# A change to a kernel

A Trainium2 kernel in raw Bass for eight cores. Each change is traced through the code before it is run; then its result is given, and at the end why.

## The inputs

From the reference program:

~~~python
D_MODEL = 1024
BATCH = 8
SEQ = 2048
DEPTH = 2
DEC_BATCH = 128
DEC_SEQ = 4
PAST_LEN = 16384
HEAD_DIM = 64
N_HEADS = D_MODEL // 128
N_KV_HEADS = 2
Q_GROUP = N_HEADS // N_KV_HEADS
WINDOW = 128
ATTN_WIDTH = N_HEADS * HEAD_DIM
KV_WIDTH = N_KV_HEADS * HEAD_DIM
SSM_WIDTH = D_MODEL // 2
GROUP_CH = 16
SSM_GROUPS = SSM_WIDTH // GROUP_CH
SSM_STATE = 64
D_FF = 4 * D_MODEL
IN_COLS = ATTN_WIDTH + 2 * KV_WIDTH + SSM_WIDTH + 2 * D_MODEL
EPS = 1e-6
DT_MIN = 0.001
DT_MAX = 0.1
NEG_INF = -1e30
def setup_inputs(seed: int = 0) -> dict:
    key = jax.random.key(seed)
    ks = jax.random.split(key, 32)
    f32 = jnp.float32
    nrm = lambda k, shape, s: jax.random.normal(k, shape, f32) * s
    rows = min(WINDOW, PAST_LEN)
    L, G, P, GC = DEPTH, SSM_GROUPS, SSM_STATE, GROUP_CH
    n_idx = jnp.arange(P, dtype=f32)
    return {
        'x_prompt': nrm(ks[0], (BATCH, SEQ, D_MODEL), 1.0),
        'x_sample': nrm(ks[1], (DEC_BATCH, DEC_SEQ, D_MODEL), 1.0),
        'cache_k': nrm(ks[2], (L, DEC_BATCH, rows, N_KV_HEADS, HEAD_DIM), 1.0),
        'cache_v': nrm(ks[3], (L, DEC_BATCH, rows, N_KV_HEADS, HEAD_DIM), 1.0),
        'state_ssm_re': nrm(ks[4], (L, DEC_BATCH, G, P), 0.5),
        'state_ssm_im': nrm(ks[5], (L, DEC_BATCH, G, P), 0.5),
        'norm1_g': 1.0 + nrm(ks[6], (L, D_MODEL), 0.02),
        'w_in': nrm(ks[7], (L, D_MODEL, IN_COLS), D_MODEL ** -0.5),
        'b_gate': nrm(ks[8], (L, 2 * D_MODEL), 0.01),
        'q_norm_g': 1.0 + nrm(ks[9], (L, HEAD_DIM), 0.02),
        'k_norm_g': 1.0 + nrm(ks[10], (L, HEAD_DIM), 0.02),
        'attn_sinks': nrm(ks[11], (L, N_HEADS), 0.5),
        'lam_re': -0.5 + nrm(ks[12], (L, G, P), 0.01),
        'lam_im': math.pi * n_idx + nrm(ks[13], (L, G, P), 0.01),
        'log_step': jax.random.uniform(ks[14], (L, G), f32, math.log(DT_MIN), math.log(DT_MAX)),
        'b_re': nrm(ks[15], (L, G, P, GC), (2 * GC) ** -0.5),
        'b_im': nrm(ks[16], (L, G, P, GC), (2 * GC) ** -0.5),
        'c_re': nrm(ks[17], (L, G, GC, P), P ** -0.5),
        'c_im': nrm(ks[18], (L, G, GC, P), P ** -0.5),
        'd_skip': nrm(ks[19], (L, SSM_WIDTH), 1.0),
        'w_glu': nrm(ks[20], (L, SSM_WIDTH, SSM_WIDTH), SSM_WIDTH ** -0.5),
        'b_glu': nrm(ks[21], (L, SSM_WIDTH), 0.01),
        'w_attn_o': nrm(ks[22], (L, ATTN_WIDTH, D_MODEL), ATTN_WIDTH ** -0.5),
        'w_ssm_o': nrm(ks[23], (L, SSM_WIDTH, D_MODEL), SSM_WIDTH ** -0.5),
        'w_out': nrm(ks[24], (L, D_MODEL, D_MODEL), D_MODEL ** -0.5),
        'norm2_g': 1.0 + nrm(ks[25], (L, D_MODEL), 0.02),
        'w_up': nrm(ks[26], (L, D_MODEL, D_FF), D_MODEL ** -0.5),
        'w_down': nrm(ks[27], (L, D_FF, D_MODEL), D_FF ** -0.5),
    }
~~~

## The kernel

This version passes the check below. Parts that the changes do not touch are left out, as marked.

~~~python
import math
import numpy as np
from contextlib import ExitStack
import concourse.bass as bass
import concourse.mybir as mybir
from concourse.bass_utils import run_bass_kernel_spmd
F32 = mybir.dt.float32
BF16 = mybir.dt.bfloat16
I32 = mybir.dt.int32
AF = mybir.ActivationFunctionType
ALU = mybir.AluOpType
NCORES = 8
D = 1024
T = 2048
NS = 64
NT = T + NS
L = 2
EPS = 1e-6
HEAD_PERM = [0, 4, 1, 5, 2, 6, 3, 7]
TWO_PI = 2.0 * math.pi
FENCED = 5
RING = 3
GELU_SCALE = 1.5957691216057308
P_G1, P_G2, P_BG, P_QKG, P_ESK, P_ESX, P_DSK, P_BGL, P_END = 0, 16, 32, 64, 68, 76, 84, 116, 124
A_CHUNKS = [("u", 8, 512), ("kv", 8, 256), ("q", 8, 512), ("ga0", 8, 512), ("ga1", 8, 512), ("ao", 4, 1024),
            ("glu", 4, 512), ("gs0", 8, 512), ("so", 4, 1024), ("gs1", 8, 512), ("out0", 8, 512), ("out1", 8, 512)]
A_COLS = sum(k * n for _, k, n in A_CHUNKS)
A_OFF = {}
_o = 0
for _n, _k, _c in A_CHUNKS:
    A_OFF[_n] = _o
    _o += _k * _c
class Count:
    def __init__(self):
        self.v = {}
    def up(self, name, n=1):
        self.v[name] = self.v.get(name, 0) + n
        return self.v[name]
    def at(self, name):
        return self.v.get(name, 0)
class Waiter:
    def __init__(self, engine):
        self.engine = engine
        self.had = {}
    def wait_ge(self, sem, value):
        if value > self.had.get(id(sem), 0):
            self.had[id(sem)] = value
            self.engine.wait_ge(sem, value)
def bc_mid(ap2, n):
    return ap2.unsqueeze(1).to_broadcast([ap2.shape[0], n, ap2.shape[1]])
def bc_last(ap2, n):
    return ap2.unsqueeze(2).to_broadcast([ap2.shape[0], ap2.shape[1], n])
def subs_of(b):
    return [(0, 512)] if b < 3 else [(0, 256), (256, 320)]
def width_of(b):
    return 512 if b < 3 else 576
FSUBS = [(0, 0, 512), (1, 512, 512), (2, 1024, 512), (3, 1536, 288), (3, 1824, 288)]
FUNITS = [(c, s) for c in range(8) for s in range(5)]
def qk_units(b):
    ns = len(subs_of(b))
    return [("k", 0, si) for si in range(ns)] + [("q", i, si) for i in range(4) for si in range(ns)]
def block_items(b):
# ... lines 63 to 75 left out
    if b == 3:
        yield ("sav", 0, 0)
    for kind in ("ga", "ao"):
        for i in range(8):
            for si in range(ns):
# ... lines 81 to 84 left out
    for i in range(4):
        for si in range(ns):
            yield ("glu", i, si)
    if b < 3:
        yield ("ss", 2, 0)
        yield ("ss", 3, 0)
    for i in range(8):
        for kind in ("gs", "so"):
            for si in range(ns):
                yield (kind, i, si)
# ... lines 95 to 97 left out
def ffn_items():
    yield ("n2", 0, 0)
    for x in range(len(FUNITS) + 1):
        if x < len(FUNITS):
            for j in range(4):
                yield ("up", x, j)
            if x < 3:
                yield ("n2", x + 1, 0)
        if x >= 1:
            for m in range(8):
                yield ("dn", x - 1, m)
def make_plan():
    num, loads, last = {}, [], []
    count = 0
    def uses(kind, i):
        if kind in ("u", "q", "ao", "glu", "so"):
            return kind
        if kind in ("k", "v", "vs"):
            return "kv"
        if kind in ("ga", "gs", "out"):
            return kind + str(i // 4)
        return None
    for l in range(L):
# ... lines 121 to 123 left out
        for b in range(4):
            mine = {}
            for name, k, n in A_CHUNKS:
                mine[name] = len(loads)
                loads.append(("a", l, b, name, k, n))
                last.append(0)
                if name == "q" and b == 3:
                    mine["cache"] = len(loads)
                    loads.append(("cache", l, b, name, 1, 4096))
# ... lines 133 to 145 left out
        for kind, x, j in ffn_items():
# ... lines 147 to 153 left out
NUM, LOADS, LAST = make_plan()
def build_program():
    nc = bass.Bass("TRN2", target_bir_lowering=False)
    def din(name, shape, dt=F32):
        return nc.dram_tensor(name, list(shape), dt, kind="ExternalInput").ap()
    def dout(name, shape, dt=F32):
        return nc.dram_tensor(name, list(shape), dt, kind="ExternalOutput").ap()
    xt = din("xt", [128, 8, NT])
    cache_k = din("cache_k", [L, 16, 128, 128])
    cache_v = din("cache_v", [L, 16, 128, 128])
    cache_kv = din("cache_kv", [L, 128, 4096])
    st_in = din("st_in", [L, 128, 512])
    wa = din("wa", [L, 128, A_COLS])
    wf = din("wf", [L, 128, 8 * 8192])
    c_par = din("c_par", [128, P_END])
    tab_p = din("tab_p", [L, 128, 48])
    tab_b = din("tab_b", [L, 128, 1024])
    tab_c = din("tab_c", [L, 128, 1024])
    c_ident = din("c_ident", [128, 128])
    c_blk64 = din("c_blk64", [128, 128])
    c_biasp = din("c_biasp", [128, 2048])
    c_biasc = din("c_biasc", [128, 32])
    c_biasnf = din("c_biasnf", [64, 512])
    yt = dout("yt", [128, 8, NT])
    kp = dout("kp", [L, 128, 128])
    vp = dout("vp", [L, 128, 128])
    hp = dout("hp", [L, 128, 32])
    ksn = dout("ksn", [L, 128, 64])
    vsn = dout("vsn", [L, 64, 128])
    kso = dout("kso", [L, 16, 124, 128])
    vso = dout("vso", [L, 16, 124, 128])
    hs = dout("hs", [L, 128, 512])
    stack = ExitStack()
    with stack:
        def sb(name, shape, dt=F32):
            return stack.enter_context(nc.sbuf_tensor(name, list(shape), dt))
        def sem(name):
            return stack.enter_context(nc.semaphore(name))
        PSUM = stack.enter_context(nc.psum_tensor("PS", [128, 8, 512], F32))
        X = sb("X", [128, 8, NT])
        WR = [sb("wr%d" % i, [128, 4096], BF16) for i in range(RING)]
        BM = sb("BM", [128, 2, 16, 128], BF16)
        CM = sb("CM", [128, 2, 16, 128], BF16)
        TM = sb("TM", [128, 16, 128], BF16)
        PH = sb("PH", [128, 2, 16, 128], BF16)
        MAGT = sb("MAGT", [128, 16, 128])
        EB = sb("EB", [128, 8, 256], BF16)
# ... lines 201 to 207 left out
        H = sb("H", [128, 2, 16, 130], BF16)
        GE = sb("GE", [128, 2, 16])
        HC = sb("HC", [128, 2, 16])
        HM = sb("HM", [128, 2, 16])
        HT = sb("HT", [128, 2, 16])
        TS = sb("TS", [128, 26, 16])
        TKI = sb("TKI", [128, 32], I32)
        XN = sb("XN", [128, 8, 576], BF16)
        SQ = [sb("SQ%d" % i, [128, 2, 576], BF16) for i in range(2)]
        RS = sb("RS", [128, 576])
        def scope(prefix, shapes):
            st = ExitStack()
            out = {}
            for name, (shape, dt) in shapes.items():
                out[name] = st.enter_context(nc.sbuf_tensor(prefix + name, list(shape), dt))
            return st, out
        sc, A1 = scope("a_", dict(
            UY=([128, 4, 576], BF16), R2=([128, 4, 576], BF16), KT=([128, 128 + 576], BF16), VTO=([128, 5, 2, 128], BF16),
            VS=([64, 128], BF16), UP=([128, 16, 144], BF16), SQh0=([128, 512], BF16), SQh1=([128, 512], BF16),
            RSq0=([128, 512], F32), RSq1=([128, 512], F32)))
        sc2, A2 = scope("a_", dict(
            GA=([128, 8, 576], BF16), PT=([128, 2, 1024], BF16), Xc0=([128, 2, 512], BF16), Xc1=([128, 2, 512], BF16),
# ... lines 230 to 249 left out
        SG = [rb[0][:, 0:512], rb[0][:, 512:1024]]
        TX = [rb[1][:, 0:512], rb[1][:, 512:1024]]
        KF = PT[:, :, :].rearrange("p a b -> p (a b)")[:, 0:1152].bitcast(F32)
        VF = Y1[0][:, :].bitcast(F32)
        Pc = PT[:, 0, 0:512]
        Pn = PT[0:64, 0, 512:1024]
        DR = PT[:, 1, 0:512].bitcast(F32)
        sq_flat = [SQ[i][:, :, :].rearrange("p a b -> p (a b)")[:, 0:1024].bitcast(F32) for i in range(2)]
        H0 = sq_flat[0].rearrange("p (c n) -> p c n", c=2)
        HS = sq_flat[1].rearrange("p (c n) -> p c n", c=2)
# ... lines 260 to 264 left out
        PQ = UP[:, :, :].rearrange("p s j -> p (s j)")[:, 0:2048].bitcast(F32).rearrange("p (t s j) -> p t s j", t=2, s=16)
# ... lines 266 to 280 left out
        pool_up = sem("pool_up")
        w_in = [sem("w_in%d" % i) for i in range(RING)]
        mm_done = sem("mm_done")
        sq_done = sem("sq_done")
# ... lines 285 to 328 left out
        hp_out = sem("hp_out")
        ga_out = sem("ga_out")
        mixa_done = sem("mixa_done")
        glu_sig = sem("glu_sig")
        st_done = sem("st_done")
        gs_out = sem("gs_out")
        mixs_done = sem("mixs_done")
        mix_done = sem("mix_done")
        res_done = sem("res_done")
        carried = sem("carried")
        relu_done = sem("relu_done")
        hf_done = sem("hf_done")
        acc_done = sem("acc_done")
        shift_out = sem("shift_out")
        y_out = sem("y_out")
        def fence(e, n):
            e.drain().then_inc(fence_in, 1)
            e.wait_ge(fence_in, FENCED * n.up("fence"))
        def by_phase(ap2, lo, m):
            return ap2[:, 128 * lo:128 * (lo + m)].rearrange("p (d t c) -> p d t c", d=m, t=4)
        def p_col(o, l, n, i):
            return par[:, o + l * n + i:o + l * n + i + 1]
        tab_mark = {}
        def sp_program(sp):
            n, w = Count(), Waiter(sp)
            sp.dma_start(out=par[:], in_=c_par[:, :]).then_inc(par_in, 16)
            sp.dma_start(out=ident[:], in_=c_ident[:, :]).then_inc(par_in, 16)
            for b in range(4):
                c0, wd = b * 512, width_of(b)
                sp.dma_start(out=X[:, :, c0:c0 + wd], in_=xt[:, :, c0:c0 + wd]).then_inc(x_in[b], 16)
                if b == 0:
                    sp.dma_start(out=P0["biasp"][:], in_=c_biasp[:, :]).then_inc(bias_in, 16)
                    sp.dma_start(out=P0["biasc"][:], in_=c_biasc[:, :]).then_inc(bias_in, 16)
                    sp.dma_start(out=P0["biasnf"][:], in_=c_biasnf[:, :]).then_inc(bias_in, 16)
            fence(sp, n)
            for l in range(L):
                sp.dma_start(out=TS[:, 0:3, :], in_=tab_p[l].rearrange("p (a s) -> p a s", a=3)).then_inc(tab_in, 16)
                sp.dma_start(out=TB["Bi"][:], in_=tab_b[l].rearrange("p (c n) -> p c n", c=2)).then_inc(tab_in, 16)
                sp.dma_start(out=TB["Ci"][:], in_=tab_c[l].rearrange("p (c n) -> p c n", c=2)).then_inc(tab_in, 16)
                w.wait_ge(ph_step, tab_mark["ph", l])
                for b in range(4):
                    g = 4 * l + b
                    ns = len(subs_of(b))
                    w.wait_ge(u_out, n.up("u", 4 * ns))
                    for i in range(4):
                        for d in range(4):
                            sp.dma_start(out=UP[32 * d:32 * d + 32, i::4, 0:128],
                                         in_=UY[32 * i:32 * i + 32, :, 128 * d:128 * d + 128]).then_inc(up_in, 16)
                            if b == 3:
                                sp.dma_start(out=UP[32 * d:32 * d + 32, i::4, 128:144],
                                             in_=UY[32 * i:32 * i + 32, :, 512 + 16 * d:528 + 16 * d]).then_inc(up_in, 16)
                    if b == 3:
                        w.wait_ge(kf_done, 2 * (l + 1))
                        sp.dma_start(out=kp[l], in_=KF[:, 384:512]).then_inc(kf_out, 16)
                        sp.dma_start(out=ksn[l], in_=KF[:, 512:576]).then_inc(kf_out, 16)
                        w.wait_ge(vf_done, 2 * (l + 1))
                        sp.dma_start(out=vp[l], in_=VF[:, 0:128]).then_inc(vf_out, 16)
                        sp.dma_start(out=vsn[l], in_=VF[0:64, 128:256]).then_inc(vf_out, 16)
                        sp.dma_start(out=H0, in_=st_in[l].rearrange("p (c n) -> p c n", c=2)).then_inc(st_got, 16)
                    w.wait_ge(yg_done, n.up("yg", 5 if b == 3 else 4))
                    for i in range(4):
                        for d in range(4):
                            sp.dma_start(out=UY[32 * i:32 * i + 32, :, 128 * d:128 * d + 128],
                                         in_=UP[32 * d:32 * d + 32, i::4, 0:128]).then_inc(yg_in, 16)
                            if b == 3:
                                sp.dma_start(out=UY[32 * i:32 * i + 32, :, 512 + 16 * d:528 + 16 * d],
                                             in_=UP[32 * d:32 * d + 32, i::4, 128:144]).then_inc(yg_in, 16)
                    if b == 3:
                        w.wait_ge(hs_step, 8 * (l + 1))
                        sp.dma_start(out=hs[l], in_=sq_flat[1]).then_inc(hs_out, 16)
                        w.wait_ge(hc_step, tab_mark["hc", l])
                        sp.dma_start(out=hp[l].rearrange("p (c s) -> p c s", c=2), in_=HC[:, :, :]).then_inc(hp_out, 16)
                        w.wait_ge(hs_out, 16 * (l + 1))
                        w.wait_ge(hp_out, 16 * (l + 1))
                fence(sp, n)
                sp.dma_start(out=kso[l], in_=cache_k[l][:, 4:128, :]).then_inc(shift_out, 16)
                sp.dma_start(out=vso[l], in_=cache_v[l][:, 4:128, :]).then_inc(shift_out, 16)
                if l < L - 1:
                    fence(sp, n)
            for s, (blk, o, wd) in enumerate(FSUBS):
                sp.wait_ge(acc_done, 8 * (len(FUNITS) * L - 5 + s + 1))
                sp.dma_start(out=yt[:, :, o:o + wd], in_=X[:, :, o:o + wd]).then_inc(y_out, 16)
            sp.wait_ge(y_out, 16 * 5)
            sp.wait_ge(shift_out, 32 * L)
            sp.wait_ge(kf_out, 32 * L)
            sp.wait_ge(vf_out, 32 * L)
            sp.wait_ge(hs_out, 16 * L)
            sp.wait_ge(hp_out, 16 * L)
        def pe_program(pe):
            n, w = Count(), Waiter(pe)
            occ = {}
            def claim(bank):
                if bank in occ:
                    w.wait_ge(*occ[bank])
            def take():
                li = n.up("load") - 1
                w.wait_ge(w_in[li % RING], 16 * (li // RING + 1))
                return WR[li % RING]
            def group(out, pairs):
                m = len(pairs) - 1
                for i, (lh, rh) in enumerate(pairs):
                    mm = pe.matmul(out, lhsT=lh, rhs=rh, start=(i == 0), stop=(i == m))
                mm.then_inc(mm_done, 1)
                n.up("mm")
            def square_sums(piece, subs):
                w.wait_ge(sq_done, n.up("sq"))
                for si, (o, wd) in enumerate(subs):
                    if piece == 0:
                        claim(6 + si)
                    for k in range(2):
                        mm = pe.matmul(PSUM[:, 6 + si, 0:wd], lhsT=oned[:, :], rhs=SQ[piece % 2][:, k, o:o + wd],
                                       start=(piece == 0 and k == 0), stop=(piece == 3 and k == 1))
                mm.then_inc(mm_done, 1)
                n.up("mm")
# ... lines 443 to 464 left out
            def ssm_x(b, gi):
                if gi == 0:
                    w.wait_ge(up_in, n.up("up", 256 * (2 if b == 3 else 1)))
                claim(6)
                claim(7)
                for i in range(4):
                    s = 4 * gi + i
                    pe.matmul(PSUM[:, 6, i * 128:(i + 1) * 128], lhsT=BM[:, 0, s, :], rhs=UP[:, s, 0:128], start=True, stop=True)
                    mm = pe.matmul(PSUM[:, 7, i * 128:(i + 1) * 128], lhsT=BM[:, 1, s, :], rhs=UP[:, s, 0:128], start=True, stop=True)
                mm.then_inc(x_done, 1)
                occ[6] = occ[7] = (xev_done, n.up("xev"))
            def ssm_y(gi):
                bank = 6 + gi % 2
                w.wait_ge(h_done, n.up("h"))
                claim(bank)
                for i in range(4):
                    s = 4 * gi + i
                    out = PSUM[:, bank, i * 128:(i + 1) * 128]
                    pe.matmul(out, lhsT=TM[:, s, :], rhs=UP[:, s, 0:128], start=True, stop=False)
                    pe.matmul(out, lhsT=CM[:, 0, s, :], rhs=H[:, 0, s, 1:129], start=False, stop=False)
                    mm = pe.matmul(out, lhsT=CM[:, 1, s, :], rhs=H[:, 1, s, 1:129], start=False, stop=True)
                mm.then_inc(y_done, 1)
                occ[bank] = (y1_done, n.up("y1"))
            def ssm_sample():
                claim(6)
                for s in range(16):
                    for c in range(2):
                        mm = pe.matmul(PSUM[:, 6, 256 * c + 16 * s:256 * c + 16 * s + 16], lhsT=BM[:, c, s, :], rhs=UP[:, s, 128:144],
                                       start=(s == 0 and c == 0), stop=(s == 15 and c == 1))
                mm.then_inc(xs_done, 1)
                w.wait_ge(h0b_done, n.up("h0b"))
# ... lines 496 to 504 left out
            def scores(b, h, qk_base):
                i, rows = h // 2, slice(64 * (h % 2), 64 * (h % 2) + 64)
                ns = len(subs_of(b))
                w.wait_ge(qk_done, qk_base + ns * (i + 2))
# ... lines 509 to 518 left out
            def values(h):
                hp_ = h % 2
                bank = 4 + hp_
                w.wait_ge(eb_done, n.up("eb"))
                w.wait_ge(v_out, n.at("v"))
                claim(bank)
                out, Pt = PSUM[:, bank, :], PT[:, hp_, :].rearrange("p (t c) -> p t c", t=4)
                for t in (0, 2, 1):
                    pe.matmul(out[:, 128 * t:128 * t + 256], lhsT=VTO[:, 1 + t, hp_, :], rhs=Pt[:, t, :], start=(t == 0), stop=False)
                pe.matmul(out[:, 384:512], lhsT=VTO[:, 4, hp_, :], rhs=Pt[:, 3, 0:128], start=False, stop=False)
                pe.matmul(out[:, 0:128], lhsT=VTO[:, 0, hp_, :], rhs=Pt[:, 3, 128:256], start=False, stop=True).then_inc(pv_done, 1)
                occ[bank] = (at_done, n.up("at"))
            def attn_sample(l):
                CKV = take()
                CKT = CKV[:, 0:2048].rearrange("p (s j) -> p s j", s=16)
                CV = CKV[:, 2048:4096].rearrange("p (s j) -> p s j", s=16)
                claim(2)
                claim(3)
                for kv in range(2):
                    rows = slice(kv * 64, (kv + 1) * 64)
                    for sl in range(16):
                        pe.matmul(PSUM[:, 2 + kv, sl:256:16], lhsT=CKT[rows, sl, :], rhs=R2[rows, :, 512 + sl:576:16],
                                  start=True, stop=True)
                    mm = pe.matmul(PSUM[0:64, 2 + kv, 256:512], lhsT=KT[rows, 128 + 512:128 + 576], rhs=R2[rows, :, 512:576],
                                   start=True, stop=True)
                mm.then_inc(sc_done, 1)
# ... lines 545 to 547 left out
                for bank, use_ones in ((4, False), (5, True)):
                    for kv in range(2):
                        rows = slice(kv * 64, (kv + 1) * 64)
                        lh = ones[0:64, 0:64] if use_ones else VS[0:64, rows]
                        pe.matmul(PSUM[rows, bank, 0:256], lhsT=lh, rhs=Pn[:, kv * 256:(kv + 1) * 256], start=True, stop=False)
                        for sl in range(16):
                            lh2 = ones[:, 0:64] if use_ones else CV[:, sl, rows]
                            mm = pe.matmul(PSUM[rows, bank, sl:256:16], lhsT=lh2, rhs=Pc[:, kv * 256 + sl:kv * 256 + 256:16],
                                           start=False, stop=(sl == 15))
                mm.then_inc(mm_done, 1)
# ... lines 558 to 560 left out
            def block(l, b):
# ... lines 562 to 573 left out
                def stat(x):
                    o, wd = subs[units[x][2]]
                    bank = 2 + x % 2
                    w.wait_ge(sqh_done, n.up("sqh"))
                    claim(bank)
                    group(PSUM[:, bank, 0:wd], [(blk64[:, :], SQh[x % 2][:, 0:wd])])
                    occ[bank] = (rsq_ln, n.up("rsq"))
                for x, (kind, i, si) in enumerate(units):
                    o, wd = subs[si]
                    bank = (4, 5, 0, 1)[x % 4]
                    if kind == "k" and Wkv is None:
                        Wkv = take()[:, 0:2048].rearrange("p (k n) -> p k n", k=8)
                    if kind == "q" and Wq is None:
                        Wq = take()[:, :].rearrange("p (k n) -> p k n", k=8)
                    claim(bank)
# ... lines 589 to 591 left out
                    if x:
                        stat(x - 1)
                    if x == 3 * ns - 1 and b > 0:
                        ssm_x(b, 0)
                bank = (4, 5, 0, 1)[len(units) % 4]
# ... lines 597 to 625 left out
                def dense(pairs, wd, name, sm):
                    bank = d[0] % 6
                    d[0] += 1
                    claim(bank)
                    group(PSUM[:, bank, 0:wd], pairs)
                    occ[bank] = (sm, n.up(name))
# ... lines 632 to 688 left out
            def ffn(l):
                Hf = [B["H0"], B["H1"]]
                def x2(blk, k, o, wd):
                    return XN[:, k, 0:512] if blk == 0 else B["XN2"][:, k, o - 512:o - 512 + wd]
                def norm2(blk):
                    for piece in range(4):
                        square_sums(piece, subs_of(blk))
                W = {}
# ... lines 697 to 737 left out
        def act_program(act):
            n, w = Count(), Waiter(act)
            def copy(out, in_):
                return act.activation(out=out, in_=in_, func=AF.Copy)
            def sq_piece(number, blk, piece):
                c0, wd = 512 * blk, width_of(blk)
                w.wait_ge(mm_done, n.at("sums%d" % (piece % 2)))
                act.activation(out=SQ[piece % 2][:, :, 0:wd], in_=X[:, 2 * piece:2 * piece + 2, c0:c0 + wd], func=AF.Square).then_inc(sq_done, 1)
                n.v["sums%d" % (piece % 2)] = number
            def rs(num3, subs):
                w.wait_ge(mm_done, num3)
                w.wait_ge(xn_done, 8 * n.at("norms"))
                for si, (o, wd) in enumerate(subs):
                    act.activation(out=RS[:, o:o + wd], in_=PSUM[:, 6 + si, 0:wd], func=AF.Ln, bias=EPS).then_inc(rs_ln, 1)
                for si, (o, wd) in enumerate(subs):
                    w.wait_ge(rs_ln, n.up("rs_ln"))
                    act.activation(out=RS[:, o:o + wd], in_=RS[:, o:o + wd], func=AF.Exp, scale=-0.5).then_inc(rs_done, 1)
                n.up("norms")
            def tables_first(l):
                w.wait_ge(tab_in, 48 * (l + 1))
                act.activation(out=TS[:, 2, :], in_=TS[:, 2, :], func=AF.Exp).then_inc(tab_act, 1)
            def tables_trig(l):
                w.wait_ge(tab_step, tab_mark["T1", l])
                act.activation(out=TS[:, 3, :], in_=TS[:, 4, :], func=AF.Exp).then_inc(tab_act, 1)
                w.wait_ge(tab_step, tab_mark["ANG", l])
                act.activation(out=TS[:, 10:12, :], in_=TS[:, 6:8, :], func=AF.Sin).then_inc(tab_act, 1)
            def tables_bm(l):
                for c in range(2):
                    for gi in range(4):
                        x = n.up("bx")
                        w.wait_ge(bx_turned, x)
                        copy(BM[:, c, 4 * gi:4 * gi + 4, :], PSUM[:, 7 - (4 * c + gi) % 2, :].rearrange("p (s j) -> p s j", s=4)).then_inc(bm_out, 1)
            def block(l, b):
# ... lines 771 to 773 left out
                if b > 0:
                    w.wait_ge(st_done, n.at("glu"))
                for i in range(4):
                    for si, (o, wd) in enumerate(subs):
# ... lines 778 to 783 left out
                def square(x):
                    kind, i, si = units[x]
                    o, wd = subs[si]
                    w.wait_ge(mm_done, num(kind, i, si))
                    if x >= 2:
                        w.wait_ge(mm_done, num("st", x - 2))
                    act.activation(out=SQh[x % 2][:, 0:wd], in_=PSUM[:, (4, 5, 0, 1)[x % 4], 0:wd], func=AF.Square).then_inc(sqh_done, 1)
                def root(x):
                    o, wd = subs[units[x][2]]
                    w.wait_ge(mm_done, num("st", x))
                    i = n.up("rsq")
                    if x >= 2:
                        w.wait_ge(qk_done, i - 2)
                    elif b > 0:
                        w.wait_ge(mix_done, n.at("mix"))
                    act.activation(out=RSq[x % 2][:, 0:wd], in_=PSUM[:, 2 + x % 2, 0:wd], func=AF.Ln, bias=EPS).then_inc(rsq_ln, 1)
                    w.wait_ge(rsq_ln, i)
                    act.activation(out=RSq[x % 2][:, 0:wd], in_=RSq[x % 2][:, 0:wd], func=AF.Exp, scale=-0.5).then_inc(rsq_done, 1)
                def states(gi):
                    w.wait_ge(x_done, n.up("x"))
                    if gi >= 2:
                        w.wait_ge(h_done, 4 * g + gi - 1)
                    elif g > 0:
                        w.wait_ge(h_done, 4 * g)
                    copy(Xc[gi % 2][:, :, :], PSUM[:, 6:8, :]).then_inc(xev_done, 1)
# ... lines 809 to 836 left out
                def exps(h):
                    w.wait_ge(s_done, n.up("s"))
                    if h >= 2:
                        w.wait_ge(pv_done, 8 * g + h - 1)
                    elif g > 0:
                        w.wait_ge(pv_done, 8 * g)
                    if b == 3 and h == 0:
                        w.wait_ge(kf_out, 32 * (l + 1))
                        w.wait_ge(qk_done, n.at("rsq"))
                    act.activation(out=PT[:, h % 2, :], in_=PSUM[:, 2:4, :].rearrange("p a c -> p (a c)"), func=AF.Exp).then_inc(exp_done, 1)
                def denominators(i):
                    w.wait_ge(pv_done, 8 * g + 2 * i + 2)
                    if i >= 2:
                        w.wait_ge(at_done, 8 * g + 2 * (i - 1))
                    else:
                        w.wait_ge(qk_done, n.at("rsq"))
                    LD = RSq[i % 2]
                    c = P_ESX + 4 * l + i
                    act.activation(out=LD[0:64, :], in_=PSUM[64:128, 4, :], func=AF.Ln, bias=par[64:128, c:c + 1])
                    act.activation(out=LD[64:128, :], in_=PSUM[0:64, 5, :], func=AF.Ln, bias=par[0:64, c:c + 1]).then_inc(den_ln, 1)
                    w.wait_ge(den_ln, n.up("den"))
                    act.activation(out=LD[:, :], in_=LD[:, :], func=AF.Exp, scale=-1.0).then_inc(den_done, 1)
# ... lines 859 to 870 left out
                def gelu(wd):
                    i = n.up("gel")
                    w.wait_ge(gel_step, 3 * i)
                    T = T1[(i - 1) % 2]
                    act.activation(out=T[:, 0:wd], in_=T[:, 0:wd], func=AF.Sigmoid, scale=GELU_SCALE).then_inc(gelu_sig, 1)
# ... lines 876 to 899 left out
                for i in range(4):
                    for si, (o, wd) in enumerate(subs):
                        x = n.up("glu")
                        w.wait_ge(mm_done, num("glu", i, si))
                        if x - base > 2:
                            w.wait_ge(st_done, x - 2)
# ... lines 906 to 914 left out
                for i in range(8):
                    for si, (o, wd) in enumerate(subs):
# ... lines 917 to 920 left out
                        else:
                            w.wait_ge(st_done, n.at("glu"))
                        act.activation(out=SG[x % 2][:, 0:wd], in_=PSUM[:, d % 6, 0:wd], func=AF.Sigmoid,
                                       bias=p_col(P_BG, l, 16, 8 + i)).then_inc(gs_out, 1)
# ... lines 925 to 930 left out
                def squares(blk, lo):
                    for piece in (lo, lo + 1):
                        sq_piece(NUM[l, 9, "n2", blk, piece], blk, piece)
# ... lines 934 to 974 left out
        def dve_program(dve):
            n, w = Count(), Waiter(dve)
            def tt(out, a, b, o):
                return dve.tensor_tensor(out=out, in0=a, in1=b, op=o)
            def stt(out, a, s, b, o0, o1):
                return dve.scalar_tensor_tensor(out=out, in0=a, scalar=s, in1=b, op0=o0, op1=o1)
            def norm(dst, blk, gcol):
                c0, wd = 512 * blk, width_of(blk)
                w.wait_ge(rs_done, n.up("rs", len(subs_of(blk))))
                for k in range(8):
                    stt(dst(k), X[:, k, c0:c0 + wd], par[:, gcol + k:gcol + k + 1], RS[:, 0:wd], ALU.mult, ALU.mult).then_inc(xn_done, 1)
            def then(inst, mark=None):
                x = n.up("tab")
                inst.then_inc(tab_step, 1)
                if mark is not None:
                    tab_mark[mark] = x
                dve.wait_ge(tab_step, x)
            def T_(out, a, b, o, mark=None):
                then(tt(out, a, b, o), mark)
            def S_(out, a, s1, o1, mark=None):
                then(dve.tensor_scalar(out=out, in0=a, scalar1=s1, scalar2=None, op0=o1), mark)
            def C_(out, a, mark=None):
                then(dve.tensor_copy(out=out, in_=a), mark)
            LR, LI, LS, MG, T1_, T2_ = (TS[:, i, :] for i in (0, 1, 2, 3, 4, 5))
            ANG = TS[:, 6:8, :]
            KFt = TS[:, 8:10, :]
            SN, CS = TS[:, 10, :], TS[:, 11, :]
            CR, CI, T3_ = TS[:, 12, :], TS[:, 13, :], TS[:, 14, :]
            AP = {(c, k): TS[:, 15 + 2 * (k - 1) + c, :] for k in range(1, 5) for c in range(2)}
            MAG4, P4c, P4s = TS[:, 23, :], TS[:, 24, :], TS[:, 25, :]
            M1 = TS[:, 12:14, :]
            KI = TKI[:, :].rearrange("p (a s) -> p a s", a=2)
# ... lines 1007 to 1055 left out
            def sv(ap2):
                return ap2.rearrange("p (s c) -> p s c", s=16)
# ... lines 1058 to 1063 left out
                def cmul(outr, outi, ar, ai, br, bi, mark=None):
                    T_(q1, ar, br, ALU.mult)
                    T_(q2, ai, bi, ALU.mult)
                    T_(outr, q1, q2, ALU.subtract)
                    T_(q1, ar, bi, ALU.mult)
                    T_(q2, ai, br, ALU.mult)
                    T_(outi, q1, q2, ALU.add, mark)
# ... lines 1071 to 1091 left out
            def tables_t(l):
                w.wait_ge(k_lag, l + 1)
                kl = PSUM[:, 7, :].rearrange("p (s c) -> p s c", s=16)
                for d0 in range(4):
                    for k in range(4 - d0):
                        d1 = d0 + k
                        q_ = 3 - k
                        C_(TM[32 * d0:32 * d0 + 32, :, 32 * d1:32 * d1 + 32], kl[32 * q_:32 * q_ + 32, :, :],
                           ("TM", l) if (d0, k) == (3, 0) else None)
# ... lines 1101 to 1116 left out
            def ph(c, gi):
                return PH[:, c, 4 * gi:4 * gi + 4, :].rearrange("p s j -> p (s j)")
# ... lines 1119 to 1171 left out
            def gelu_head(l, gi, sample=False):
                i = n.up("gelu")
                Y, T = Y1[(i - 1) % 2], T1[(i - 1) % 2]
# ... lines 1175 to 1198 left out
            def gelu_tail(gi, sample=False):
                i = n.up("gelt")
                Y, T = Y1[(i - 1) % 2], T1[(i - 1) % 2]
                w.wait_ge(gelu_sig, i)
                if sample:
                    tt(UP[:, :, 128:144], Y[:, 0:256].rearrange("p (s j) -> p s j", s=16), T[:, 0:256].rearrange("p (s j) -> p s j", s=16),
                       ALU.mult).then_inc(yg_done, 1)
                else:
                    tt(UP[:, 4 * gi:4 * gi + 4, 0:128], Y[:, :].rearrange("p (s j) -> p s j", s=4), T[:, :].rearrange("p (s j) -> p s j", s=4),
                       ALU.mult).then_inc(yg_done, 1)
# ... lines 1209 to 1231 left out
            def block(l, b):
# ... lines 1233 to 1251 left out
                def mask(h):
                    w.wait_ge(exp_done, 8 * g + h + 1)
                    pv = PT[:, h % 2, :].rearrange("p (t c) -> p t c", t=4)
                    tt(pv, pv, bc_mid(EB[:, h, :], 4), ALU.mult).then_inc(eb_done, 1)
                def attn(i):
                    w.wait_ge(den_done, 4 * g + i + 1)
                    tt(R2[0:64, i, 0:512], PSUM[0:64, 4, :], RSq[i % 2][0:64, :], ALU.mult).then_inc(at_done, 1)
                    tt(R2[64:128, i, 0:512], PSUM[64:128, 5, :], RSq[i % 2][64:128, :], ALU.mult).then_inc(at_done, 1)
                for h in range(8):
                    mask(h)
                    if h < 6:
                        step(1)
                    elif h == 6:
                        step(2)
                    else:
                        step(2)
                    if h >= 2 and h % 2 == 0:
                        attn(h // 2 - 1)
                attn(3)
# ... lines 1271 to 1299 left out
                def mixa(i):
                    for si, (o, wd) in enumerate(subs):
                        w.wait_ge(mm_done, num("ao", i, si))
                        tt(GA[:, i, o:o + wd], GA[:, i, o:o + wd], PSUM[:, d[0] % 6, 0:wd], ALU.mult).then_inc(mixa_done, 1)
                        d[0] += 1
# ... lines 1305 to 1323 left out
                for i in range(4):
                    for si, (o, wd) in enumerate(subs):
                        x = n.up("glu")
                        w.wait_ge(glu_sig, x)
                        nd, lo = (4, 0) if b < 3 else (2, 2 * si)
# ... lines 1329 to 1333 left out
                for i in range(8):
                    d += ns
                    for si, (o, wd) in enumerate(subs):
                        x = n.up("gs")
                        w.wait_ge(gs_out, x)
                        w.wait_ge(mm_done, num("so", i, si))
                        if x > 2:
                            w.wait_ge(mix_done, x - 2)
# ... lines 1342 to 1352 left out
            def ffn(l):
                def norm2(blk):
                    c0, wd = 512 * blk, width_of(blk)
                    dst = (lambda k: XN[:, k, 0:512]) if blk == 0 else (lambda k: B["XN2"][:, k, c0 - 512:c0 - 512 + wd])
                    norm(dst, blk, P_G2 + 8 * l)
                norm2(0)
                norm2(1)
                for x, (c, s) in enumerate(FUNITS):
                    blk, o, wd = FSUBS[s]
                    if c == 0 and s < 2:
                        norm2(s + 2)
                    for m in range(8):
# ... lines 1365 to 1384 left out
                w.wait_ge(ph_step, tab_mark["ph", l])
                for b in range(4):
                    block(l, b)
                fence(dve, n)
                ffn(l)
                if l < L - 1:
                    fence(dve, n)
        def pool_program(pool):
            n, w = Count(), Waiter(pool)
            def load(upto):
                while n.at("load") < min(upto, len(LOADS)):
                    li = n.up("load") - 1
                    kind, l, b, name, k, cols = LOADS[li]
                    if li >= RING:
                        w.wait_ge(mm_done, LAST[li - RING])
                    if kind == "a":
                        src = wa[l][:, A_OFF[name]:A_OFF[name] + k * cols]
                    elif kind == "cache":
                        src = cache_kv[l]
                    else:
                        src = wf[l][:, b * 8192 + (4096 if kind == "dn" else 0):b * 8192 + (8192 if kind == "dn" else 4096)]
                    pool.dma_start(out=WR[li % RING][:, 0:k * cols], in_=src).then_inc(w_in[li % RING], 16)
            def phases(l):
                P4c, P4s = TS[:, 24, :], TS[:, 25, :]
                def then(inst):
                    x = n.up("ph")
                    inst.then_inc(ph_step, 1)
                    pool.wait_ge(ph_step, x)
                def T_(out, a, b, o):
                    then(pool.tensor_tensor(out=out, in0=a, in1=b, op=o))
                w.wait_ge(tab_step, tab_mark["P4", l])
                then(pool.tensor_copy(out=PHc32[:, :, 0], in_=P4c))
                then(pool.tensor_copy(out=PHs32[:, :, 0], in_=P4s))
                m = 1
                while m < 128:
# ... lines 1420 to 1431 left out
                    m *= 2
                then(pool.tensor_copy(out=PH[:, 0, :, :], in_=PHc32))
                then(pool.tensor_copy(out=PH[:, 1, :, :], in_=PHs32))
                then(pool.tensor_copy(out=P4c, in_=PHc32[:, :, 127]))
                then(pool.tensor_copy(out=P4s, in_=PHs32[:, :, 127]))
            def block(l, b):
                g = 4 * l + b
# ... lines 1439 to 1445 left out
                if b < 3:
                    pool.tensor_copy(out=KT[:, 0:128], in_=KT[:, 512:640]).then_inc(carried, 1)
                    pool.tensor_copy(out=VTO[:, 0, :, :], in_=VTO[:, 4, :, :]).then_inc(carried, 1)
                load(base + 10 + extra)
                def mix(i):
                    for o, wd in subs_of(b):
                        x = n.up("mix")
                        w.wait_ge(mixs_done, x)
                        pool.tensor_tensor(out=GA[:, i, o:o + wd], in0=GA[:, i, o:o + wd], in1=TX[x % 2][:, 0:wd], op=ALU.add).then_inc(mix_done, 1)
                for i in range(8):
                    mix(i)
# ... lines 1457 to 1460 left out
            def ffn(l):
                base = n.at("blocks")
                load(base + 3)
                for x, (c, s) in enumerate(FUNITS):
                    blk, o, wd = FSUBS[s]
                    if x >= 2:
                        w.wait_ge(mm_done, NUM[l, 9, "dn", x - 2, 7])
                    for j in range(4):
                        i = n.up("up")
                        w.wait_ge(relu_done, i)
                        R = B["R%d" % (j % 2)]
                        pool.tensor_tensor(out=B["H%d" % (x % 2)][:, j, 0:wd], in0=R[:, 0:wd], in1=R[:, 0:wd], op=ALU.mult).then_inc(hf_done, 1)
                    if s == 4:
                        load(base + 2 * c + 4)
                    if s == 0 and c > 0:
                        load(base + 2 * (c - 1) + 5)
                n.up("blocks", 16)
            load(3)
            pool.dma_start(out=blk64[:], in_=c_blk64[:, :]).then_inc(blk_in, 16)
            fence(pool, n)
            for l in range(L):
                pool.memset(KT[:, 0:128], 0.0).then_inc(carried, 1)
                pool.memset(VTO[:, 0, :, :], 0.0).then_inc(carried, 1)
                pool.memset(VTO[:, 1:5, 0, 64:128], 1.0)
                pool.memset(VTO[:, 1:5, 1, 0:64], 1.0).then_inc(pool_up, 1)
                phases(l)
                for b in range(4):
                    block(l, b)
                fence(pool, n)
                ffn(l)
                if l < L - 1:
                    fence(pool, n)
        for l_ in range(L):
            tab_mark["ph", l_] = (l_ + 1) * (2 + 6 * 8 + 4)
# ... lines 1495 to 1500 left out
_NC_CACHE = {}
ORDER = np.arange(128).reshape(32, 4).T.reshape(128)
TOK = np.concatenate([128 * b + ORDER for b in range(16)])
def _consts():
# ... lines 1505 to 1519 left out
    biasc = np.zeros((128, 32), np.float32)
    for kv in range(2):
        for hq in range(4):
            h = kv * 4 + hq
            for qi in range(4):
                jj = np.arange(128)
                biasc[:, kv * 16 + hq * 4 + qi] = np.where(jj >= qi, -slopes[h] * (128 + qi - jj), -30000.0)
    biasnf = np.full((64, 512), -30000.0, np.float32)
    for ip in range(4):
        for slp in range(16):
            r = ip * 16 + slp
            for kv in range(2):
                for hq in range(4):
                    h = kv * 4 + hq
                    for qi in range(ip, 4):
                        biasnf[r, kv * 256 + hq * 64 + qi * 16 + slp] = -slopes[h] * (qi - ip)
    return dict(c_ident=ident, c_blk64=blk, c_biasp=biasp.reshape(128, 2048), c_biasc=biasc, c_biasnf=biasnf)
def _tiles(w, k):
    n = w.shape[1]
    return w.reshape(k, 128, n).transpose(1, 0, 2).reshape(128, k * n)
def kernel(**inp):
    f = lambda a: np.ascontiguousarray(np.asarray(a), dtype=np.float32)
    qperm = np.concatenate([np.arange(h * 64, (h + 1) * 64) for h in HEAD_PERM])
    w_in, w_glu, w_ao, w_so = f(inp['w_in']), f(inp['w_glu']), f(inp['w_attn_o']), f(inp['w_ssm_o'])
    w_out, w_up, w_down = f(inp['w_out']), f(inp['w_up']), f(inp['w_down'])
    wa = np.zeros((L, 128, A_COLS), np.float32)
    wf = np.zeros((L, 128, 8 * 8192), np.float32)
    for l in range(L):
        m = w_in[l]
        part = dict(u=m[:, 768:1280], kv=m[:, 512:768], q=m[:, 0:512][:, qperm], ga0=m[:, 1280:1792], ga1=m[:, 1792:2304],
                    ao=w_ao[l][qperm], glu=w_glu[l], gs0=m[:, 2304:2816], so=w_so[l], gs1=m[:, 2816:3328],
                    out0=w_out[l][:, 0:512], out1=w_out[l][:, 512:1024])
        for name, k, n in A_CHUNKS:
            wa[l][:, A_OFF[name]:A_OFF[name] + k * n] = _tiles(part[name], k)
        for c in range(8):
            wf[l][:, c * 8192:c * 8192 + 4096] = _tiles(w_up[l][:, c * 512:(c + 1) * 512], 8)
# ... lines 1556 to 1558 left out
    for l in range(L):
# ... lines 1560 to 1569 left out
        par[:, P_DSK + 16 * l:P_DSK + 16 * l + 16] = np.tile(f(inp['d_skip'])[l].reshape(16, 32).T, (4, 1))
        par[:, P_BGL + 4 * l:P_BGL + 4 * l + 4] = f(inp['b_glu'])[l].reshape(4, 128).T
    sp = lambda a: a.reshape(16, 128).T
# ... lines 1573 to 1575 left out
    for l in range(L):
# ... lines 1577 to 1579 left out
        for c, (bn, cn) in enumerate((("b_re", "c_re"), ("b_im", "c_im"))):
            bb = f(inp[bn])[l].reshape(16, 2, 64, 16)
            cc = f(inp[cn])[l].reshape(16, 2, 16, 64)
            for gl in range(2):
                tab_b[l, gl * 64:(gl + 1) * 64, c, :, gl, :] = bb[:, gl].transpose(1, 0, 2)
                tab_c[l, gl * 64:(gl + 1) * 64, c, :, gl, :] = cc[:, gl].transpose(2, 0, 1)
    shared = dict(wa=wa, wf=wf, c_par=par, tab_p=tab_p, tab_b=tab_b.reshape(L, 128, 1024), tab_c=tab_c.reshape(L, 128, 1024))
    shared.update(_consts())
    x_prompt, x_sample = f(inp['x_prompt']), f(inp['x_sample'])
# ... lines 1589 to 1592 left out
    for c in range(NCORES):
        m = dict(shared)
        rows = slice(c * 16, (c + 1) * 16)
        xs = x_sample[rows].transpose(1, 0, 2).reshape(NS, D)
        xall = np.concatenate([x_prompt[c][TOK], xs], axis=0)
# ... lines 1598 to 1609 left out
    R = list(res.results)
# ... lines 1611 to 1634 left out
~~~

## The check

Each version is built for the chip and then run in the instruction-level simulator with its race detector on. The run must end, and the outputs must be finite and agree with the reference within bounds. A version can fail by a data race, a semaphore race, a deadlock, NaN or inf, wrong values, a read of memory that it has not written, or a refusal by the build. The simulator fills memory that was never written with NaN and refuses most reads of bytes that still belong to an earlier tile.

## Change 1, to the kernel above

~~~diff
--- before.py
+++ after.py
@@ -174,6 +174,7 @@
     c_biasp = din("c_biasp", [128, 2048])
     c_biasc = din("c_biasc", [128, 32])
     c_biasnf = din("c_biasnf", [64, 512])
+    wab = nc.dram_tensor("wab", [L, 128, A_COLS], BF16, kind="Internal").ap()
     yt = dout("yt", [128, 8, NT])
     kp = dout("kp", [L, 128, 128])
     vp = dout("vp", [L, 128, 128])
@@ -341,6 +342,8 @@
         acc_done = sem("acc_done")
         shift_out = sem("shift_out")
         y_out = sem("y_out")
+        wab_out = sem("wab_out")
+        wab_cast = sem("wab_cast")
         def fence(e, n):
             e.drain().then_inc(fence_in, 1)
             e.wait_ge(fence_in, FENCED * n.up("fence"))
@@ -361,10 +364,20 @@
                     sp.dma_start(out=P0["biasc"][:], in_=c_biasc[:, :]).then_inc(bias_in, 16)
                     sp.dma_start(out=P0["biasnf"][:], in_=c_biasnf[:, :]).then_inc(bias_in, 16)
             fence(sp, n)
+            def keep(names):
+                for name in names:
+                    li = n.up("kept") - 1
+                    _, l, b, nm, k, cols = LOADS[li]
+                    assert (l, b, nm) == (0, 0, name)
+                    w.wait_ge(w_in[li % RING], 16 * (li // RING + 1))
+                    sp.dma_start(out=wab[0][:, A_OFF[name]:A_OFF[name] + k * cols],
+                                 in_=WR[li % RING][:, 0:k * cols]).then_inc(wab_out, 16)
             for l in range(L):
                 sp.dma_start(out=TS[:, 0:3, :], in_=tab_p[l].rearrange("p (a s) -> p a s", a=3)).then_inc(tab_in, 16)
                 sp.dma_start(out=TB["Bi"][:], in_=tab_b[l].rearrange("p (c n) -> p c n", c=2)).then_inc(tab_in, 16)
                 sp.dma_start(out=TB["Ci"][:], in_=tab_c[l].rearrange("p (c n) -> p c n", c=2)).then_inc(tab_in, 16)
+                if l == 0:
+                    keep(("u", "kv", "q"))
                 w.wait_ge(ph_step, tab_mark["ph", l])
                 for b in range(4):
                     g = 4 * l + b
@@ -385,6 +398,8 @@
                         sp.dma_start(out=vp[l], in_=VF[:, 0:128]).then_inc(vf_out, 16)
                         sp.dma_start(out=vsn[l], in_=VF[0:64, 128:256]).then_inc(vf_out, 16)
                         sp.dma_start(out=H0, in_=st_in[l].rearrange("p (c n) -> p c n", c=2)).then_inc(st_got, 16)
+                    if g == 0:
+                        keep(("ga0", "ga1", "ao", "glu"))
                     w.wait_ge(yg_done, n.up("yg", 5 if b == 3 else 4))
                     for i in range(4):
                         for d in range(4):
@@ -393,6 +408,8 @@
                             if b == 3:
                                 sp.dma_start(out=UY[32 * i:32 * i + 32, :, 512 + 16 * d:528 + 16 * d],
                                              in_=UP[32 * d:32 * d + 32, i::4, 128:144]).then_inc(yg_in, 16)
+                    if g == 0:
+                        keep(("gs0", "so", "gs1", "out0", "out1"))
                     if b == 3:
                         w.wait_ge(hs_step, 8 * (l + 1))
                         sp.dma_start(out=hs[l], in_=sq_flat[1]).then_inc(hs_out, 16)
@@ -409,6 +426,7 @@
                 sp.wait_ge(acc_done, 8 * (len(FUNITS) * L - 5 + s + 1))
                 sp.dma_start(out=yt[:, :, o:o + wd], in_=X[:, :, o:o + wd]).then_inc(y_out, 16)
             sp.wait_ge(y_out, 16 * 5)
+            sp.wait_ge(wab_out, 16 * 12)
             sp.wait_ge(shift_out, 32 * L)
             sp.wait_ge(kf_out, 32 * L)
             sp.wait_ge(vf_out, 32 * L)
@@ -1397,8 +1415,14 @@
                     kind, l, b, name, k, cols = LOADS[li]
                     if li >= RING:
                         w.wait_ge(mm_done, LAST[li - RING])
-                    if kind == "a":
+                    if RING <= li < RING + 12:
+                        w.wait_ge(wab_out, 16 * (li - RING + 1))
+                    if kind == "a" and (l, b) == (0, 0):
                         src = wa[l][:, A_OFF[name]:A_OFF[name] + k * cols]
+                    elif kind == "a":
+                        if l > 0 and b == 0:
+                            w.wait_ge(wab_cast, 16 * 12)
+                        src = wab[l][:, A_OFF[name]:A_OFF[name] + k * cols]
                     elif kind == "cache":
                         src = cache_kv[l]
                     else:
@@ -1474,6 +1498,10 @@
                         load(base + 2 * c + 4)
                     if s == 0 and c > 0:
                         load(base + 2 * (c - 1) + 5)
+                    if l < L - 1 and x >= 6 and x % 2 == 0 and x // 2 - 3 < 12:
+                        name, k, cols = A_CHUNKS[x // 2 - 3]
+                        part = slice(A_OFF[name], A_OFF[name] + k * cols)
+                        pool.dma_start(out=wab[l + 1][:, part], in_=wa[l + 1][:, part]).then_inc(wab_cast, 16)
                 n.up("blocks", 16)
             load(3)
             pool.dma_start(out=blk64[:], in_=c_blk64[:, :]).then_inc(blk_in, 16)
~~~

### Trace

**Step 1. Hunks in order.**
- Header: `wab`, an Internal DRAM tensor [2, 128, A_COLS], BF16.
- Semaphores: `wab_out`, `wab_cast`.
- `sp_program`: `keep(names)` waits `w_in[li % RING]`, then copies `WR[li % RING]` to `wab[0]`, incrementing `wab_out` by 16.
- Three call sites: ("u","kv","q") before the `ph_step` wait; ("ga0","ga1","ao","glu") at g == 0 before `yg_done`; ("gs0","so","gs1","out0","out1") after the `yg_in` copies.
- End of SP: wait `wab_out` ≥ 192.
- `load`: for 3 ≤ li < 15 a wait `wab_out` ≥ 16*(li-2); the source becomes `wab[l]` except for (l, b) = (0, 0); l > 0 with b == 0 waits `wab_cast` ≥ 192.
- Pool `ffn(0)`: twelve DMAs `wa[1]` → `wab[1]`, on `wab_cast`.

**Step 2. Operands.** `keep` moves BF16 SBUF to BF16 DRAM on the SP queue, with no cast. The Pool cast DMA turns F32 into BF16; the Trainium skill, "DMA: Bandwidth & Descriptors", allows a cast only on a GpSimd-issued DMA, and this one is. Loads from `wab` are BF16 to BF16 on the Pool queue, legal too. Slices agree: the `wab[0]` slice has k*cols columns, and `WR` is read over 0:k*cols. The largest is 8*512 = 4*1024 = 4096, the slot width. SBUF does not grow.

**Step 3. Indices of `keep`.** `LOADS` begins with the twelve A_CHUNKS of l = 0, b = 0: u 0, kv 1, q 2, ga0 3, ga1 4, ao 5, glu 6, gs0 7, so 8, gs1 9, out0 10, out1 11. Lines 121 to 123 are left out; the assert would expose an earlier entry. `n.up("kept") - 1` runs 0 to 11 in the same order. Waits: li=0 `w_in[0]` ≥ 16, li=3 `w_in[0]` ≥ 32, li=11 `w_in[2]` ≥ 64. Each matches the load's own increment, as in the PE's `take`. The data copied is therefore landed data.

**Step 4. Can SP and Pool block each other?** Load 3 needs `wab_out` ≥ 16, from a copy SP issues after load 0, without depending on load 3. Load 6 (glu) needs 64, the fourth copy (ga0), which needs only load 3. SP's second `keep` ends by needing load 6, which needs mm_done `LAST[3]`, the end of ga0. Gates precede glu in `block_items`, and the glu matmul is what needs `yg_in`. So ga0's end does not appear to need the `yg_in` copies behind this `keep`. The third call ends at load 11, needing `LAST[8]` (so) and 144, the ninth copy, so; SP has nothing to supply in the gs/so loop except copies already issued. Load 14 needs all twelve copies, and copy 11 needs load 11 only. The exact load points in Pool's `block` are partly left out, so their placement cannot be checked, but no cycle appears in the printed lines.

**Step 5. What does a partial wait on `wab_out` prove?** The first `keep` runs

`w.wait_ge(w_in[li % RING], ...)`
`sp.dma_start(out=wab[0]..., in_=WR[li % RING]...).then_inc(wab_out, 16)`

three times. `load(3)` has issued all three loads, so li = 0, 1, 2 pass their `w_in` waits with no Pool wait between them. Nothing makes SP wait on `wab_out` between copies. Copies 0, 1 and 2 can be in flight together, all on one semaphore.

Pool at li=3 executes `w.wait_ge(wab_out, 16 * 1)`, then writes `WR[0]`. It needs copy 0 to have finished reading `WR[0]`. Each copy adds 16 as sixteen engine increments. The value 16 can come from copy 0's sixteen, or eight from copy 0 with eight from copies 1 and 2. The same page states that when two DMAs in flight share a semaphore, the wait for 16·(k+1) can pass before DMA k has landed, because the next DMA's early engine completions fill the count; completion is not FIFO per issuing engine. It asks for one semaphore per in-flight slot.

Is there another ordering that saves the wait? `w.wait_ge(mm_done, LAST[0])` orders load 3 after the PE's reads of `WR[0]`, not after SP's DMA. `w_in` belongs to the loads. The `fence` calls come before the first `keep` and after the last block. No printed wait closes it.

**Step 6. Middle and last trips.** li=4 waits 32 with copies 0 to 2 out, again ambiguous; li=5 waits 48, the total of the first call. Copy 3 can be issued as soon as load 3 lands, and that load is issued after 16, so it may also be out while li=4 and li=5 wait for 32 and 48. At li=12 the wait is 160, while SP may already have issued copies 10 and 11: load 11 is issued on Pool before load 12. Only li=14, at 192, is a full total. That load also covers later b = 1, 2, 3 reads of `wab[0]`, since Pool's `Waiter` has then seen every copy. For li=12 and 13, the reads of u and kv in `wab[0]` rest on the ambiguous counts.

**Step 7. How this differs from the other DMA counts.** `tab_in` is waited at 48 per layer, `up_in` at 256 or 512 per block, `kf_out` at 32 per layer: each the total of everything then issued. `w_in` is one semaphore per ring slot. `wab_out` is the one DMA stream waited at prefixes with younger DMAs outstanding.

**Step 8. `wab_cast`.** The condition x ≥ 6, even, x//2-3 < 12 gives x = 6, 8, ..., 28: twelve DMAs for 40 units. The first l = 1 load is base+16, reached by `load(base + 2 * (c - 1) + 5)` at c=7, s=0, x=35, which asks for base+17. All twelve casts are issued by then, and 16*12 is the full count, so this wait has one meaning. Layer 1's later blocks follow it on Pool. `wab[1]` is written wholly, since the A_CHUNKS slices tile A_COLS.

**Step 9. Weighing.** Shapes, dtypes, indices, `wab_cast` and the liveness visible here hold. The flaw met first is Pool's `wab_out` ≥ 16 at li=3, which increments of three unordered SP copies can satisfy. Its consequence would be load 3 overwriting `WR[0]` under copy 0, a data race behind the semaphore race. Actual timing may leave the values right, because the PE's use of u comes much later, but a race detector judges the ordering, not the timing. The forecast is a semaphore race on `wab_out`, with a data race on `WR` as second choice.

Verdict before the run: it fails with a semaphore race (chance of passing: 8 in 100).

### Result

The version failed with a semaphore race.

~~~text
SemaphoreRace: Pool (I-7611) waits for semaphore $181 wab_out >= 16, which can be met by SP (I-8890) (incremented it to 16) and also by SP (I-8894) (incremented it to 48): on hardware the wait may pass after either.
~~~

## Trying a fix

Step 5 found this: the message's 16 is Pool's wait before load 3. SP's I-8890 and I-8894 are likely copies 0 and 2 of the first keep, bringing wab_out to 16 and 48. Every prefix wait needs an unambiguous count, hence one semaphore per ring slot.

~~~diff
--- before.py
+++ after.py
@@ -343,5 +343,5 @@
         shift_out = sem("shift_out")
         y_out = sem("y_out")
-        wab_out = sem("wab_out")
+        wab_out = [sem("wab_out%d" % i) for i in range(RING)]
         wab_cast = sem("wab_cast")
         def fence(e, n):
@@ -372,5 +372,5 @@
                     w.wait_ge(w_in[li % RING], 16 * (li // RING + 1))
                     sp.dma_start(out=wab[0][:, A_OFF[name]:A_OFF[name] + k * cols],
-                                 in_=WR[li % RING][:, 0:k * cols]).then_inc(wab_out, 16)
+                                 in_=WR[li % RING][:, 0:k * cols]).then_inc(wab_out[li % RING], 16)
             for l in range(L):
                 sp.dma_start(out=TS[:, 0:3, :], in_=tab_p[l].rearrange("p (a s) -> p a s", a=3)).then_inc(tab_in, 16)
@@ -427,5 +427,6 @@
                 sp.dma_start(out=yt[:, :, o:o + wd], in_=X[:, :, o:o + wd]).then_inc(y_out, 16)
             sp.wait_ge(y_out, 16 * 5)
-            sp.wait_ge(wab_out, 16 * 12)
+            for kept in wab_out:
+                sp.wait_ge(kept, 16 * (12 // RING))
             sp.wait_ge(shift_out, 32 * L)
             sp.wait_ge(kf_out, 32 * L)
@@ -1417,5 +1418,5 @@
                         w.wait_ge(mm_done, LAST[li - RING])
                     if RING <= li < RING + 12:
-                        w.wait_ge(wab_out, 16 * (li - RING + 1))
+                        w.wait_ge(wab_out[li % RING], 16 * (li // RING))
                     if kind == "a" and (l, b) == (0, 0):
                         src = wa[l][:, A_OFF[name]:A_OFF[name] + k * cols]
~~~

Copy li + 3 waits for load li + 3, which Pool issues only after its wait for copy li, so each slot has one copy in flight. Loads 12 to 14 wait for 64 on their slots, covering all twelve copies before later reads of wab[0]. Two more semaphores are needed, a small risk. A cycle through Pool's left-out load points, or a fault that the first report hid, remains possible but less likely than a pass. Chance of passing: 86 in 100.

The patched version passed the check.

The run confirms that counts per ring slot end the reported race, with no second fault behind it; the patched version was not run on a chip. The patch cures the fault: copies of different slots may still overlap, and nothing of the change is given up except two more semaphores. The Pool load points in left-out lines hid no deadlock in this check. No other printed place needs mending: `wab_cast` is waited for only at its total.

## Why change 1 failed

The deciding rule is on the Trainium skill's page "DMA: Bandwidth & Descriptors": a DMA's 16 is made of increments from engines that finish independently, and completion is not FIFO per issuing engine, so a prefix of a shared semaphore names no particular DMA while a younger one may be in flight beside the older.

Before the change the PE was the reader of the `WR` slots, and `mm_done` counted its reads. That wait still orders load 3 after the PE's reads of `WR[0]`, but not after SP's. A chip is exposed too: the saved u could be corrupted for later blocks. How often was not measured.

The trace in hindsight. The forecast before the first run was right, by the real cause, and step 5 decided it.

Step 6 is false in "Copy 3 can be issued as soon as load 3 lands": the second `keep` also stands behind SP's `ph_step` and `u_out` waits and the `up_in` copies. Its values 32, 48, 160 and 192 recount correctly. Step 4's "which needs only load 3" leaves out the same waits, and its "copy 11 needs load 11 only" leaves out SP's wait for `yg_done` as well.

Step 4's liveness rested partly on Pool's left-out `block`; the patched version, with the same `keep` calls, passes, which settles that doubt for the check. Step 8's base also rests on unprinted lines. Step 9's data race on `WR` would be a consequence of the same fault; in the patched version the count per slot closes it.

To carry over. When a change adds a stream of DMAs on one semaphore and an engine waits for part of the total, check whether a younger DMA of that stream can be in flight at the wait without having been ordered after the completion of the older ones; if so, the count does not show that the older one has finished with its buffer.
